# A change to a kernel

A Trainium2 kernel in raw Bass. Each change is traced through the code before it is run; then its result is given, and at the end why.

## The inputs

From the reference program:

~~~python
D_MODEL = 1024
BATCH = 1
SEQ = 1024
DEPTH = 1
DEC_BATCH = 8
DEC_SEQ = 1
PAST_LEN = 8192
PAGE_SIZE = 128
MLA_HEADS = 8
MLA_NOPE = 64
MLA_ROPE = 32
MLA_VDIM = 64
Q_LORA = 384
KV_LORA = 256
HG_HEADS = 4
HG_DK = 128
HG_DV = 128
HG_CHUNK = 32
MLA_WIDTH = MLA_HEADS * MLA_VDIM
HG_QK = HG_HEADS * HG_DK
HG_WIDTH = HG_HEADS * HG_DV
MIX_WIDTH = MLA_WIDTH + HG_WIDTH
OFF_CKV = Q_LORA
OFF_KR = OFF_CKV + KV_LORA
OFF_HG = OFF_KR + MLA_ROPE
IN_COLS = OFF_HG + 2 * HG_QK + 2 * HG_WIDTH
MEM_TOKENS = 256
MEM_HEADS = 4
MEM_HDIM = 128
D_FF = 2816
CONV_W = 3
Q_BLOCK = 128
ROPE_BASE = 10000.0
EPS = 1e-6
kernel_name = 'hybrid_mla_hgrn2_decode_step'
~~~

The reference program's inputs, by name, type and shape:

~~~text
x_prompt: float32 [1, 1024, 1024]
x_sample: float32 [8, 1, 1024]
mem_prompt: float32 [1, 256, 1024]
cache_ckv: float32 [1, 640, 128, 256]
cache_krope: float32 [1, 640, 128, 32]
page_table: int32 [8, 64]
cache_mem_k: float32 [1, 8, 256, 4, 128]
cache_mem_v: float32 [1, 8, 256, 4, 128]
state_hgrn: float32 [1, 8, 4, 128, 128]
state_conv: float32 [1, 8, 2, 2816]
norm_mix: float32 [1, 1024]
w_in: float32 [1, 1024, 2720]
norm_q: float32 [1, 384]
norm_kv: float32 [1, 256]
w_uq: float32 [1, 384, 8, 96]
w_uk: float32 [1, 256, 8, 64]
w_uv: float32 [1, 256, 8, 64]
hg_lb_raw: float32 [2, 512]
norm_hg: float32 [1, 128]
w_out: float32 [1, 1024, 1024]
norm_memx: float32 [1, 1024]
norm_mem: float32 [1, 1024]
w_mq: float32 [1, 1024, 4, 128]
w_mk: float32 [1, 1024, 4, 128]
w_mv: float32 [1, 1024, 4, 128]
w_mo: float32 [1, 4, 128, 1024]
norm_ffn: float32 [1, 1024]
w_up: float32 [1, 1024, 5632]
conv_w: float32 [1, 3, 2816]
conv_b: float32 [1, 2816]
w_down: float32 [1, 2816, 1024]
norm_final: float32 [1024]
~~~

## The kernel

This version passes the check below. Parts that the changes do not touch are left out, as marked.

~~~python
from contextlib import ExitStack
import numpy as np
import concourse.bass as bass
from concourse import mybir
ALU = mybir.AluOpType
ACT = mybir.ActivationFunctionType
AX = mybir.AxisListType.X
F32 = mybir.dt.float32
F32R = mybir.dt.float32r
I32 = mybir.dt.int32
U32 = mybir.dt.uint32
P = 128
D = 1024
KD = D // P
T = 1024
NT = T // P
NS = 8
TT = T + NS
NCH = 3
CH = TT // NCH
PAGE = 128
NPG = 64
H = 8
NOPE, ROPE, VD = 64, 32, 64
QK = NOPE + ROPE
QL, KVL = 384, 256
KQ, KV = QL // P, KVL // P
HG = 4
# ... lines 29 to 34 left out
MT = 256
# ... lines 36 to 43 left out
SCALE = float(QK) ** -0.5
MSCALE = float(P) ** -0.5
NEG = -1e30
GP = 16
NG = NPG // GP
# ... lines 49 to 52 left out
def build_program(nc, i, o):
    ctx = ExitStack()
    with ctx:
        top = [(nc.sbuf_base + 31) // 32 * 32]
        def at(name, shape, dt, off):
            return nc.alloc_sbuf_tensor_at(name, shape, dt, offset=off)
# ... lines 59 to 64 left out
        def place(start, end, *items):
            out = []
            for name, shape, dt in items:
                out.append(at(name, shape, dt, start))
                start += (size(shape) + 31) // 32 * 32
            assert start <= end, (items[-1][0], start - end)
            return out
        ident = keep("ident", [P, P])
        causal = keep("causal", [P, P])
        hmask = keep("hmask", [P, P], U32)
        ones = keep("ones", [P, P])
# ... lines 76 to 79 left out
        gains = keep("gains", [P, 56])
# ... lines 81 to 91 left out
        S0 = top[0]
        RB1 = keep("RB1", [P, TT])
        RB2 = keep("RB2", [P, TT])
        SQ = keep("SQ", [P, TT])
        SS = keep("SS", [P, TT])
        S1 = top[0]
        A0 = top[0]
        XH = keep("XH", [P, KD, TT], F32R)
        XL = keep("XL", [P, KD, TT], F32R)
        A1 = B0 = top[0]
        B1 = 229344
        PS = ctx.enter_context(nc.psum_tensor("PS", [P, 8, 512], F32))
        xstage = place(B0, B1, *[(f"xstage{n}", [P, D], F32) for n in range(4)])
        crow, cvrow, scrow = place(B0 + 4 * 4096, B1, ("crow", [54, P], F32), ("cvrow", [88, P], F32), ("scrow", [16, FF], F32))
        HGO, t1, v0, vtok = place(B0, B1, ("HGO", [P, HG, TT], F32), ("t1", [P, TT], F32), ("v0", [P, TT], F32), ("vtok", [P, NT, P], F32))
        t0, tqa, t2, ketok, U, Sst, AT, RM = place(
            B0 + (HG + 3) * TT * 4, B1, *[(n, [P, TT], F32) for n in ("t0", "tqa", "t2")], ("ketok", [P, NT, P], F32),
            ("U", [P, 4, 4, P], F32), ("Sst", [P, 17, P], F32), ("AT", [P, 2, 4, P], F32), ("RM", [P, P], F32))
        lbt, dec, smp = place(atail_at, atail_at + NF * 40, ("lbt", [P, 24], F32), ("dec", [P, 32], F32), ("smp", [P, 64], F32))
# ... lines 111 to 138 stand in the diff
        Ps = place(S0, S0 + 4128, *[(f"Ps{n}", [P, 512], F32) for n in range(2)])
        PTs = place(S0 + 2 * 4128, S0 + 3 * 4128, *[(f"PTs{n}", [P, 4, P], F32) for n in range(2)])
        dsm = at("dsm", [P, TT], F32, S0 + 4128)
# ... lines 142 to 171 left out
        def sem(name):
            return ctx.enter_context(nc.semaphore(name))
        psum_full = {"d": sem("dense_full"), "r": sem("rec_full")}
        freed = {n: sem(f"freed_{n}") for n in ("v", "s", "rv", "rs")}
# ... lines 176 to 179 left out
        hi_done, lo_done, sq_done, ss_done = sem("hi_done"), sem("lo_done"), sem("sq_done"), sem("ss_done")
        rstd_new, rstd_raw = sem("rstd_new"), sem("rstd_raw")
# ... lines 182 to 186 left out
        f_exp, f_den, f_rec, f_sig, f_new, f_log = [sem(n) for n in ("f_exp", "f_den", "f_rec", "f_sig", "f_new", "f_log")]
        b_new, b_exp, b_nexp, chain_new = [sem(n) for n in ("b_new", "b_exp", "b_nexp", "chain_new")]
        gate_new, g_exp, g_den, g_rec, qk_new = [sem(n) for n in ("gate_new", "g_exp", "g_den", "g_rec", "qk_new")]
        o_sq, o_ms, o_rstd = sem("o_sq"), sem("o_ms"), sem("o_rstd")
        os_ms, os_rstd, os_new = sem("os_ms"), sem("os_rstd"), sem("os_new")
        ones_set = sem("ones_set")
        wuk_in, qs_new, qz_new = sem("wuk_in"), sem("qs_new"), sem("qz_new")
        page_in = [sem(f"page_in{n}") for n in range(4)]
        part_zero, kr_turned, kp_turned, kp_used = [sem(n) for n in ("part_zero", "kr_turned", "kp_turned", "kp_used")]
        g_max, seq_w, seq_wd, seq_l, seq_o = sem("g_max"), sem("seq_w"), sem("seq_wd"), sem("seq_l"), sem("seq_o")
        c_new, c_exp, c_diff, c_fac, ls_new, lat_new = [sem(n) for n in ("c_new", "c_exp", "c_diff", "c_fac", "ls_new", "lat_new")]
        cat_hi, cat_lo = sem("cat_hi"), sem("cat_lo")
        mem_in, mk_out, mv_out = sem("mem_in"), sem("mk_out"), sem("mv_out")
        m_max, m_new, om_hi = sem("m_max"), sem("m_new"), sem("om_hi")
        sk_in, sv_in = [sem(f"sk_in{n}") for n in range(2)], sem("sv_in")
        qs_set, prod_done, s_max, s_exp, s_new2 = sem("qs_set"), sem("prod_done"), sem("s_max"), sem("s_exp"), sem("s_new2")
        ab_new, conv_new, conv_exp, act_new, act_hi, act_lo = [sem(n) for n in ("ab_new", "conv_new", "conv_exp", "act_new", "act_hi", "act_lo")]
        tail_out = sem("tail_out")
        y_out = [sem(f"y_out{n}") for n in range(4)]
# ... lines 206 to 212 stand in the diff
            before = [last_of[b] for b in banks if b in last_of]
            stream = "r" if by[0] == "r" else "d"
            nth[stream] += 1
            nth[by] += 1
            uses[key] = (nth[stream], banks, by, nth[by], before, stream)
            for b in banks:
                last_of[b] = (by, nth[by])
        dense_set = [0]
        def use_dense(key, by="v"):
            dense_set[0] ^= 1
            use(key, [3 * dense_set[0] + n for n in range(3)], by)
        def use_sums(key):
            use(key, [3 * (dense_set[0] ^ 1) + n for n in range(3)], "s")
        def use_stat(key):
            use(key, [6, 7], "s")
            use((key, "samples"), [6], "s")
        def full(eng, key):
            eng.wait_ge(psum_full[uses[key][5]], uses[key][0])
        def emptied(eng, key):
            eng.wait_ge(freed[uses[key][2]], uses[key][3])
        def bank(key, n=0):
            return PS[:, uses[key][1][n], :]
        def chunks(key, lo=0, hi=P, n=CH):
            b = uses[key][1]
            return PS[lo:hi, b[0]:b[0] + NCH, 0:n]
        def by3(ap):
            return ap.rearrange("p (c n) -> p c n", c=NCH)
        jobs, job_no = [], {}
        def job(name, k, pieces):
            job_no[name] = len(jobs)
            jobs.append((name, k, pieces))
        def cols(w, a, b):
            return w[:, a:b].rearrange("(k p) m -> p k m", p=P)
        w_in, w_uq = i["w_in"][0], i["w_uq"][0].rearrange("c h d -> c (h d)")
        w_uk, w_uv = i["w_uk"][0].rearrange("l h n -> l (h n)"), i["w_uv"][0].rearrange("l h n -> l (h n)")
        for h in range(HG):
# ... lines 249 to 263 stand in the diff
        w_mq, w_mk, w_mv = (i[n][0].rearrange("d h e -> d (h e)") for n in ("w_mq", "w_mk", "w_mv"))
        w_up, w_down = i["w_up"][0], i["w_down"][0]
        for c in range(KD):
            job(("out", c), KD, [(0, cols(w_out, c * P, c * P + P))])
# ... lines 268 to 292 left out
        hi_before, ss_before, a_, b_ = {}, {}, 0, 0
# ... lines 294 to 324 left out
        for h in range(HG):
            for name in ("f", "g", "q", "i"):
                use_dense((name, h))
# ... lines 328 to 353 stand in the diff
            use(("S", u), [2 * (h % 2)] if q < 4 else [2 * (h % 2), 2 * (h % 2) + 1], "s")
        plan_s(units[0]), plan_s(units[1])
        for n, u in enumerate(units):
# ... lines 357 to 456 left out
        def _(sp):
# ... lines 458 to 464 left out
            for name, n in (("norm_mix", 8), ("norm_memx", 8), ("norm_mem", 8), ("norm_ffn", 8), ("norm_final", 8),
                            ("norm_q", 3), ("norm_kv", 2), ("norm_hg", 1), ("hg_lb_raw", 8)):
                src = i[name] if name == "norm_final" else i[name].rearrange("a c -> (a c)")
                sp.dma_start(crow[row:row + n, :], src.rearrange("(k p) -> k p", p=P)).then_inc(consts_in, 16)
# ... lines 469 to 472 left out
            sp.dma_start(OTMP[0:GT, 0, 0:GP].bitcast(I32), i["page_table"].rearrange("b (g j) -> (b g) j", j=GP)).then_inc(consts_in, 16)
# ... lines 474 to 477 left out
            for j in range(2, len(jobs)):
                load_weight(sp, j)
                if j % 4 == 2 and 4 < j <= 4 * HG + 2:
                    h = j // 4 - 1
                    if h:
# ... lines 483 to 494 stand in the diff
                    for m in range(2):
                        sp.dma_start(mraw[m][:, :], i["mem_prompt"][0, m * P:m * P + P]).then_inc(mem_in, 16)
                if j == job_no[("mv", 3)]:
                    full(sp, ("mq", MH - 1))
                    for b in range(NS):
                        sp.dma_start(sV[b][:, :, :], i["cache_mem_v"][0, b].rearrange("(t p) h e -> p t (h e)", p=P)).then_inc(sv_in, 16)
# ... lines 501 to 507 stand in the diff
                emptied(sp, ("y", n, 0)), emptied(sp, ("y", n, 1))
# ... lines 509 to 516 left out
        def sequence_values(eng, step, b):
# ... lines 518 to 521 left out
            eng.tensor_tensor(Oacc[:, b, :], Og[:, 0, :], Og[:, 1, :], ALU.add).then_inc(seq_o, 1)
        @block.gpsimd
        def _(gp):
            steps = [0]
            def step(ins):
                steps[0] += 1
                ins.then_inc(pstep, 1)
                gp.wait_ge(pstep, steps[0])
            def split_weight(j):
# ... lines 531 to 534 left out
                hi, lo, raw = (r[j % 2][:, 0:k * P] for r in (whi, wlo, wraw))
# ... lines 536 to 558 left out
        def _(pe):
            def begin(key):
                for by, n in uses[key][4]:
                    pe.wait_ge(freed[by], n)
            def end(ins, stream="d"):
                ins.then_inc(psum_full[stream], 1)
            def dense(name, hi, lo, ready, n=CH, m=P, order=None, tile=lambda t: t, then=lambda t: None):
                j, k = job_no[name], jobs[job_no[name]][1]
                begin(name)
                pe.wait_ge(w_split, j + 1)
                wh, wl = wtile(whi, j), wtile(wlo, j)
                for t in order or range(k):
                    ready(t)
# ... lines 572 to 591 stand in the diff
                end(ins)
            def sample_sums(stage):
                key = ("stat_" + stage, "samples")
                begin(key)
                end(pe.matmul(bank(key)[:, 0:NS], ones[:, :], SS[:, T:TT], start=True, stop=True))
            def turn(key, tiles):
                begin(key)
                at_ = 0
                for tile in tiles:
                    w = tile.shape[0]
                    ins = pe.transpose(bank(key)[0:tile.shape[1], at_:at_ + w], tile, ident[0:w, 0:w])
                    at_ += w
                end(ins, uses[key][5])
# ... lines 605 to 617 left out
            def mix_ready(k):
# ... lines 619 to 678 left out
            def recurrence(h, slot):
# ... lines 680 to 709 left out
                elif slot == 29:
                    hg_sample_turn_out(h)
            for h in range(HG):
                for n, name in enumerate(("f", "g", "q", "i")):
                    dense((name, h), XH, XL, mix_ready, then=lambda t: recurrence(h - 1, 8 * n + t) if h
# ... lines 715 to 731 stand in the diff
                begin(key)
# ... lines 733 to 749 stand in the diff
                begin(key)
                w = (q + 1) * P
                for c0 in range(0, w, 512):
                    c1 = min(w, c0 + 512)
                    ins = pe.matmul(bank(key, c0 // 512)[:, 0:c1 - c0], qT[0:QK, h, q * P:q * P + P], kT[0:QK, h, c0:c1],
# ... lines 755 to 762 left out
            def attention_values(n, u):
# ... lines 764 to 766 left out
                for m in range(q + 1):
                    for hh in range(2):
# ... lines 769 to 771 left out
                        ins = pe.matmul(PS[r:r + 64, uses[key][1][0], 0:P], V[:, m, c:c + VD], PTr[hh][:, m, :],
                                        start=(m == 0), stop=(m == q), skip_group_check=True)
# ... lines 774 to 780 stand in the diff
                turn_probabilities(n, u)
# ... lines 782 to 796 left out
            def part_scores(g):
                begin(("pp", g, 0)), begin(("pp", g, 1))
                b, kr = g // NG, KRT[:, g % 2, :]
# ... lines 800 to 891 left out
            for h in range(MH):
                dense(("mq", h), BH, BL, lambda t: pe.wait_ge(lo_done, hi_before["memx"] + t + 1),
                      then=memory_turns if h == 1 else lambda t: None)
# ... lines 895 to 967 left out
            for kind, what in ffn_order():
                if kind == "up":
                    for name in ("a", "b"):
                        dense((name, what), BH, BL, lambda t: pe.wait_ge(lo_done, hi_before["ffn"] + t + 1),
                              then=lambda t: sample_sums("ffn") if (name, what, t) == ("b", 0, 0) else None)
# ... lines 973 to 987 left out
            for n in range(NT + 1):
                w = P if n < NT else NS
                for half in range(2):
                    key = ("y", n, half)
                    begin(key)
                    for k in range(4):
                        pe.wait_ge(hi_done, hi_before["final"] + 4 * half + k + 1)
# ... lines 995 to 997 left out
        def _(act):
            steps = [0]
            def step(ins):
                steps[0] += 1
                ins.then_inc(sstep, 1)
                act.wait_ge(sstep, steps[0])
            def rstd_rows(key, out, width):
                full(act, key)
                if key == "stat_mem":
                    src, var = bank(key)[:, 0:MT], SS[:, 0:MT]
                else:
                    src, var, = chunks(key), by3(SS[:, :])
                    out = by3(out)
                act.activation(var, src, ACT.Identity, bias=eps[:, 0:1], scale=1.0 / width)
                step(act.activation(out, src, ACT.Ln, bias=eps[:, 0:1], scale=1.0 / width))
                act.activation(out, out, ACT.Exp, scale=-0.5).then_inc(freed["s"], 1)
            def rstd_columns(stage, out, width):
                key = "stat_" + stage
                full(act, key)
                b = uses[key][1][0]
                act.activation(SS[:, 0:T], PS[:, b:b + 2, :].rearrange("p b n -> p (b n)"), ACT.Identity, bias=eps[:, 0:1], scale=1.0 / width).then_inc(freed["s"], 1)
                key = (key, "samples")
                full(act, key)
                act.activation(SS[:, T:TT], bank(key)[:, 0:NS], ACT.Identity, bias=eps[:, 0:1], scale=1.0 / width).then_inc(freed["s"], 1)
                emptied(act, key)
                step(act.activation(out, SS[:, :], ACT.Ln))
                act.activation(out, out, ACT.Exp, scale=-0.5).then_inc(rstd_raw, 1)
            def rstd(out, src, width, done):
                step(act.activation(out, src, ACT.Ln, bias=eps[0:out.shape[0], 0:1], scale=1.0 / width))
                act.activation(out, out, ACT.Exp, scale=-0.5).then_inc(done, 1)
            def split_and_square(stage, gain, src, hi, ready, n):
                for k in range(n):
                    ready(k)
                    act.activation(hi[:, k, :], src[:, k, :], ACT.Copy, scale=gains[:, gain + k:gain + k + 1]).then_inc(hi_done, 1)
                    if k:
                        if k > 1:
                            act.wait_ge(ss_done, ss_before[stage] + k - 1)
                        act.activation(SQ[:, 0:src.shape[2]], src[:, k, :], ACT.Square).then_inc(sq_done, 1)
                    else:
                        act.activation(SS[:, 0:src.shape[2]], src[:, k, :], ACT.Square).then_inc(sq_done, 1)
# ... lines 1038 to 1078 left out
            for h in range(HG + 1):
# ... lines 1080 to 1100 left out
                if here:
                    act.wait_ge(f_new, h + 1)
                    act.activation(t2[:, 0:T], t0[:, 0:T], ACT.Ln).then_inc(f_log, 1)
                    act.wait_ge(g_raw, h + 1)
                    act.activation(v0[:, :], HGO[:, h, :], ACT.Exp, scale=-1.0).then_inc(g_exp, 1)
                if h:
                    update_out(r, 1, 2), update_out(r, 1, 3)
                if here:
                    act.wait_ge(b_new, h + 1)
                    act.activation(t2[:, 0:T], t0[:, 0:T], ACT.Exp).then_inc(b_exp, 1)
                    act.activation(t0[:, 0:T], t0[:, 0:T], ACT.Exp, scale=-1.0).then_inc(b_nexp, 1)
# ... lines 1112 to 1115 left out
                if here:
                    if h:
# ... lines 1118 to 1157 stand in the diff
                act.wait_ge(p_max, n + 1)
# ... lines 1159 to 1161 left out
                act.activation(Pr[n % 2][:, 0:w], PS[:, b0:b0 + 2, :].rearrange("p b k -> p (b k)")[:, 0:w], ACT.Exp,
                               bias=small[:, 96 + n % 4:97 + n % 4], accum_out=small[:, 100 + n % 4:101 + n % 4]).then_inc(freed["s"], 1)
            emptied(act, "ckvs")
            exp_scores(0, units[0])
            exp_scores(1, units[1])
# ... lines 1167 to 1172 stand in the diff
                act.activation(PTr[n % 2][:, 0:m, :].rearrange("p m q -> p (m q)"), bank(("pt", u, 0))[:, 0:m * P], ACT.Copy).then_inc(freed["s"], 1)
                if n + 2 < len(units):
                    exp_scores(n + 2, units[n + 2])
# ... lines 1176 to 1184 stand in the diff
                act.activation(out, src, ACT.Copy).then_inc(freed["s"], 1)
            for n in (0, 2):
                copy_out(("wk", n), wukT[0:NOPE, 2 * n:2 * n + 2, :].rearrange("p h l -> p (h l)"), bank(("wk", n))[0:NOPE, :])
# ... lines 1188 to 1190 left out
            def group_exp(g):
# ... lines 1192 to 1194 left out
                act.activation(Ps[g % 2][:, :].rearrange("p (t r c) -> p r t c", t=4, r=4),
                               bank(("ps", g)).rearrange("p (r t c) -> p r t c", t=4, r=4), ACT.Exp, bias=nmax[:, g:g + 1], accum_out=lsum[:, g:g + 1])\
                   .then_inc(freed["s"], 1)
            def sequence_weights(b):
# ... lines 1199 to 1202 left out
                act.activation(wgt, nmax[:, NG * b:NG * b + NG], ACT.Exp, bias=nmS[:, b:b + 1], scale=-1.0).then_inc(seq_wd, 1)
# ... lines 1204 to 1224 left out
            for n in range(KD):
# ... lines 1226 to 1228 left out
                src = MO[:, t, :] if t < 4 else HGO[:, t - 4, :]
# ... lines 1230 to 1303 left out
        def _(ve):
            steps = [0]
            def step(ins):
                steps[0] += 1
                ins.then_inc(vstep, 1)
                ve.wait_ge(vstep, steps[0])
# ... lines 1310 to 1316 left out
            def take_now(ins, by="v"):
                take(ins, by)
                ve.wait_ge(freed[by], taken[by])
# ... lines 1320 to 1345 left out
            split_no, added = [0], [0]
            def split_and_sum(gain, src, hi, lo, n, before=lambda k: None):
                w = src.shape[2]
                for k in range(n):
                    before(k)
                    split_no[0] += 1
                    ve.wait_ge(hi_done, split_no[0])
                    if lo is not None:
                        ve.scalar_tensor_tensor(out=lo[:, k, :], in0=src[:, k, :], scalar=gains[:, gain + k:gain + k + 1],
                                                in1=hi[:, k, :], op0=ALU.mult, op1=ALU.subtract).then_inc(lo_done, 1)
                    ve.wait_ge(sq_done, split_no[0])
                    if k:
                        if k > 1:
                            ve.wait_ge(ss_done, added[0])
                        added[0] += 1
                        ve.tensor_tensor(SS[:, 0:w], SS[:, 0:w], SQ[:, 0:w], ALU.add).then_inc(ss_done, 1)
# ... lines 1362 to 1367 left out
            def refine(key, r, w=TT):
                if (key, "samples") in uses:
                    raw[0] += 1
                    ve.wait_ge(rstd_raw, raw[0])
                else:
                    emptied(ve, key)
                var, r = SS[:, 0:w], r[:, 0:w]
                step(ve.scalar_tensor_tensor(out=var, in0=var, scalar=-0.5, in1=r, op0=ALU.mult, op1=ALU.mult))
                step(ve.tensor_tensor(var, var, r, ALU.mult))
                ve.scalar_tensor_tensor(out=r, in0=var, scalar=1.5, in1=r, op0=ALU.add, op1=ALU.mult).then_inc(rstd_new, 1)
                refined[0] += 1
                ve.wait_ge(rstd_new, refined[0])
            refined = [0]
            def scaled(key, out, r):
                full(ve, key)
                take_now(ve.tensor_tensor(by3(out), chunks(key), by3(r), ALU.mult))
# ... lines 1384 to 1467 left out
            def hg_sample_out(h):
# ... lines 1469 to 1475 left out
                ve.tensor_reduce(OTMP[0:NS, 2, 0:1], OTMP[0:NS, 1, :], AX, ALU.add).then_inc(os_ms, 1)
# ... lines 1477 to 1485 left out
            for h in range(HG + 1):
                r, here = h - 1, h < HG
                if h:
                    scaled(("i", r), v0[:, :], RB1[:, :])
                    hg_scores(r, 0)
                    hg_scores(r, 1)
                if here:
                    scaled(("f", h), t0[:, :], RB1[:, :])
# ... lines 1494 to 1500 stand in the diff
                    hg_sample_states(r)
# ... lines 1502 to 1506 left out
                if here:
                    hg_inputs(h)
# ... lines 1509 to 1515 stand in the diff
                    hg_denominator(h, v0, g_exp, g_den)
                    hg_sums(h)
                if h:
                    hg_chain(r, 1)
                    hg_sample_out(r)
# ... lines 1521 to 1526 stand in the diff
                if here:
# ... lines 1528 to 1530 left out
                if here:
# ... lines 1532 to 1573 stand in the diff
            def softmax_max(n, u):
# ... lines 1575 to 1692 left out
            for n in range(KD):
                t = (n + 4) % KD
                src = MO[:, t, :] if t < 4 else HGO[:, t - 4, :]
                ve.wait_ge(cat_hi, n + 1)
                ve.tensor_tensor(CLo[:, t, :], src, CHi[:, t, :], ALU.subtract).then_inc(cat_lo, 1)
            def residual(name):
                def add(k):
# ... lines 1700 to 1835 left out
    ins, outs = {}, {}
    for name, a in arrays.items():
        ins[name] = nc.dram_tensor(f"in_{name}_dram", a.shape, mybir.dt.from_np(a.dtype), kind="ExternalInput").ap()
# ... lines 1839 to 1843 left out
~~~

## The check

Each version is built for the chip and then run in the instruction-level simulator with its race detector on. The run must end, and the outputs must be finite and agree with the reference within bounds. A version can fail by a data race, a semaphore race, a deadlock, NaN or inf, wrong values, a read of memory that it has not written, or a refusal by the build. The simulator fills memory that was never written with NaN and refuses most reads of bytes that still belong to an earlier tile. The race detector takes semaphore waits and drains, with what follows from them, as order. Queue order serves between TensorE's matmuls and transposes, except in the row-tile case below; on another engine it does not order a compute instruction's write after an earlier compute instruction's read, whatever the distance. It also counts as data races, when nothing orders them, two engines on one PSUM bank and 32-partition quadrant, reads included; two matmuls from different row tiles of one tiling mode into one bank and quadrant; and two Pool instructions in which different Q7 cores both read or both write the same 16 partitions, the cores being counted from each operand's start partition. A wait on an engine's compute instruction covers its earlier compute instructions. Most reads of SBUF or PSUM bytes last written under another tensor's name are refused, padding included.

## Change 1, to the kernel above

~~~diff
--- before.py
+++ after.py
@@ -111,28 +111,31 @@
         tq = [tqa, SQ]
         SB = at("SB", [P, NS, P], F32, S0 + 4128)
         OTMP = at("OTMP", [P, NS, P], F32, S0 + 3 * 4128)
-        (ckvT, trig, cqr, cqh, cql) = place(
-            B0 + HG * TT * 4, B1, ("ckvT", [P, KV, TT], F32), ("trig", [P, TT], F32),
-            ("cqr", [P, KQ, TT], F32), ("cqh", [P, KQ, TT], F32R), ("cql", [P, KQ, TT], F32R))
+        (cqr, ckvT, trig, cqh, cql) = place(
+            B0 + HG * TT * 4, B1, ("cqr", [P, KQ, TT], F32), ("ckvT", [P, KV, TT], F32), ("trig", [P, TT], F32),
+            ("cqh", [P, KQ, TT], F32R), ("cql", [P, KQ, TT], F32R))
         R1 = B0 + HG * TT * 4
-        Q0 = R1 + KV * TT * 4 + TT * 4
-        V, ckh, ckl = place(Q0, B1, ("V", [P, NT, 512], F32), ("ckh", [P, KV, TT], F32R),
-                               ("ckl", [P, KV, TT], F32R))
-        ckvo, kro = place(Q0 + 16384, B1, ("ckvo", [P, NT + 1, KVL], F32), ("kro", [P, NT + 1, ROPE], F32))
-        MO, PT1 = place(Q0 + 16384, B1, ("MO", [P, 4, TT], F32), ("PT1", [P, NT, P], F32))
+        Q0 = R1 + KQ * TT * 4
+        ckh, ckl0 = place(R1, Q0, ("ckh", [P, KV, TT], F32R), ("ckl0", [P, TT], F32R))
         Pr = place(R1, Q0, *[(f"Pr{n}", [P, T], F32) for n in range(2)])
         PT0, = place(R1 + KV * TT * 4, Q0, ("PT0", [P, NT, P], F32))
+        MO, V, PT1 = place(Q0, B1, ("MO", [P, 4, TT], F32), ("V", [P, NT, 512], F32), ("PT1", [P, NT, P], F32))
+        V1 = Q0 + 4 * TT * 4
+        kro, ckvos = place(V1 + 16384, B1, ("kro", [P, NT + 1, ROPE], F32), ("ckvos", [NS, KVL], F32))
+        ckvo, = place(S0, S0 + 2 * 4128, ("ckvo", [P, NT, KVL], F32))
         PTr = [PT0, PT1]
         qT, kT = place(A0, A1, ("qT", [P, H, TT], F32), ("kT", [P, H, TT], F32))
+        cos4, sin4, ropeA = (at(n, [P, TT], F32, A0 + (H + 4 + k) * TT * 4) for k, n in enumerate(("cos4", "sin4", "ropeA")))
+        ckl1 = at("ckl1", [P, TT], F32R, A0 + (2 * H - 1) * TT * 4)
+        ropeB, ckl = RB1, [ckl0, ckl1]
         wuv = at("wuv", [P, KV, 512], F32, S0 + 3 * 4128)
         wuk = at("wuk", [P, KV, 512], F32, S0 + 2 * 4128)
         rc0, rk0, rc1, rk1, rc2, rk2, Oacc, qlat, qr, sel32 = place(
             A0, A1, *[x for n in range(3) for x in ((f"rc{n}", [P, GP, KVL], F32), (f"rk{n}", [P, GP, ROPE], F32))],
             ("Oacc", [P, NS, KVL], F32), ("qlat", [P, KV, NS, H], F32), ("qr", [P, NS, H], F32), ("sel32", [P, 32], F32))
-        pieces, qlatR, rc3, rk3 = place(R1, Q0 + 16384, ("pieces", [P, 4, 512], F32), ("qlatR", [P, 2 * KV * 2, NS, H], F32),
-                                      ("rc3", [P, GP, KVL], F32), ("rk3", [P, GP, ROPE], F32))
+        pieces, qlatR, rk3 = place(R1, Q0, ("pieces", [P, 4, 512], F32), ("qlatR", [P, 2 * KV * 2, NS, H], F32), ("rk3", [P, GP, ROPE], F32))
+        rc3, Og = place(V1, B1, ("rc3", [P, GP, KVL], F32), ("Og", [P, NG, KVL], F32))
         rc, rk = [rc0, rc1, rc2, rc3], [rk0, rk1, rk2, rk3]
-        Og, = place(Q0 + 16384 + 4 * TT * 4, B1, ("Og", [P, NG, KVL], F32))
         KPT = at("KPT", [P, KSLOTS, 1024], F32, W0)
         KRT = at("KRT", [P, 2, 512], F32, W0 + KSLOTS * 4096)
         wukT = at("wukT", [P, H, KVL], F32, R1)
@@ -206,7 +209,7 @@
         cs_out = sem("cs_out")
         trig_in, wuv_in, ckv_out, kr_out = sem("trig_in"), sem("wuv_in"), sem("ckv_out"), sem("kr_out")
         kv_sq, kv_sum, kv_new, kv_hi, kv_lo, krT_new = [sem(n) for n in ("kv_sq", "kv_sum", "kv_new", "kv_hi", "kv_lo", "krT_new")]
-        trigq_new, q_new, krk_new = sem("trigq_new"), sem("q_new"), sem("krk_new")
+        trig4_in, cq_new, q_new, krk_new = sem("trig4_in"), sem("cq_new"), sem("q_new"), sem("krk_new")
         p_max, p_new = sem("p_max"), sem("p_new")
         uses, nth, last_of = {}, {"d": 0, "r": 0, "v": 0, "s": 0, "rv": 0, "rs": 0}, {}
         def use(key, banks, by):
@@ -249,15 +252,18 @@
             for n, name in enumerate(("f", "g", "q", "i")):
                 base = OFF_HG + {"q": 0, "f": 512, "i": 1024, "g": 1536}[name] + h * P
                 job((name, h), KD, [(0, cols(w_in, base, base + P))])
+        for c in range(KQ):
+            job(("cq", c), KD, [(0, cols(w_in, c * P, (c + 1) * P))])
         for c in range(KV):
             job(("ckv", c), KD, [(0, cols(w_in, OFF_CKV + c * P, OFF_CKV + (c + 1) * P))])
         job("kr", KD, [(0, cols(w_in, OFF_KR - NOPE, OFF_KR + ROPE)), (96, cols(w_in, OFF_KR + 16, OFF_KR + 32)),
                        (112, cols(w_in, OFF_KR, OFF_KR + 16))])
-        for c in range(KQ):
-            job(("cq", c), KD, [(0, cols(w_in, c * P, (c + 1) * P))])
-        for h in range(H):
-            job(("uq", h), KQ, [(0, cols(w_uq, h * QK, h * QK + QK)), (96, cols(w_uq, h * QK + 80, h * QK + 96)),
-                                (112, cols(w_uq, h * QK + 64, h * QK + 80))])
+        for p2 in range(H // 2):
+            job(("un", p2), KQ, [(64 * n, cols(w_uq, h * QK, h * QK + NOPE)) for n, h in enumerate((2 * p2, 2 * p2 + 1))])
+        for g in range(2):
+            at64 = [h * QK + NOPE for h in range(4 * g, 4 * g + 4)]
+            job(("ur", g), KQ, [(32 * n, cols(w_uq, a, a + 32)) for n, a in enumerate(at64)])
+            job(("us", g), KQ, [(32 * n + 16 * m, cols(w_uq, a + 16 - 16 * m, a + 32 - 16 * m)) for n, a in enumerate(at64) for m in range(2)])
         for p2 in range(H // 2):
             job(("uk", p2), KV, [(0, cols(w_uk, p2 * P, p2 * P + P))])
         w_out, w_mo = i["w_out"][0], i["w_mo"][0].rearrange("h e d -> (h e) d")
@@ -328,26 +334,25 @@
                 if (name, h) == ("f", 0):
                     use_stat("stat_mix")
             plan_recurrence(h)
-        for c in range(KV):
-            use_dense(("ckv", c))
+        for name in (("cq", 0), ("cq", 1), ("cq", 2), ("ckv", 0)):
+            use_dense(name)
+        use_stat("stat_q")
+        use_dense(("ckv", 1))
         use_dense("kr")
-        use_dense(("cq", 0))
-        use_dense(("cq", 1))
-        use_dense("stat_kv", "s")
-        use_dense(("cq", 2))
-        for h in range(H):
-            use_dense(("uq", h))
-            if h == 0:
-                use_sums("stat_q")
-        for n in range(NT):
-            use(("v", n), [6 + n % 2], "s")
+        use(("stat_kv"), [6, 7], "s")
+        use_dense(("un", 0), "s")
+        use(("stat_kv", "samples"), [6], "s")
+        for p2 in range(1, H // 2):
+            use_dense(("un", p2), "s")
+        for g in range(2):
+            use_dense(("ur", g)), use_dense(("us", g))
         for p2 in range(H // 2):
             use_dense(("uk", p2), "s")
-        for n in range(0, NT, 2):
-            use(("ckvo", n), [6], "v")
-        use("kro", [7], "s")
-        use("ckvs", [6], "v")
-        use("krs", [7], "s")
+        rows_out = [("ckvo", 0), ("ckvo", 2), ("ckvo", 4), ("ckvo", 6), "kro", "ckvs", "krs"]
+        for n in range(NT):
+            use(("v", n), [6], "s")
+            if n < len(rows_out):
+                use(rows_out[n], [7], "s" if rows_out[n] in ("kro", "krs") else "v")
         units = [(q, h) for q in range(NT) for h in range(H)]
         def plan_s(u):
             q, h = u
@@ -483,12 +488,11 @@
                         sp.wait_ge(sb_out, 16 * h)
                         full(sp, ("so", h - 1, 1))
                     sp.dma_start(SB[:, :, :], i["state_hgrn"][0, :, h].rearrange("b k v -> k b v")).then_inc(sb_in, 16)
-                if j == job_no[("cq", 2)]:
+                if j == job_no["kr"]:
                     full(sp, ("o", HG - 1, 1))
                     sp.dma_start(trig[0:64, :], i["trig"]).then_inc(trig_in, 16)
                 if j == job_no[("uk", H // 2 - 1)]:
-                    full(sp, ("uq", H - 1))
-                    sp.wait_ge(q_new, H)
+                    sp.wait_ge(rstd_new, 3)
                     sp.dma_start(wuk[:, :, :], cols(w_uk, 0, H * NOPE)).then_inc(wuk_in, 16)
                 if j == job_no[("mq", 0)]:
                     full(sp, ("out", KD - 1))
@@ -501,7 +505,12 @@
                         if b >= 2:
                             emptied(sp, ("qb", b - 2))
                         sp.dma_start(sK[b % 2][:, :, :], i["cache_mem_k"][0, b].rearrange("(t p) h e -> p t (h e)", p=P)).then_inc(sk_in[b % 2], 16)
-                if j == job_no[("uq", 2)]:
+                if j == job_no[("un", 3)]:
+                    full(sp, "kr")
+                    for r in range(4):
+                        sp.dma_start(cos4[32 * r:32 * r + 32, :], i["trig"][0:32, :]).then_inc(trig4_in, 16)
+                        sp.dma_start(sin4[32 * r:32 * r + 32, :], i["trig"][32:64, :]).then_inc(trig4_in, 16)
+                if j == job_no[("us", 1)]:
                     sp.wait_ge(rstd_new, 3)
                     sp.dma_start(wuv[:, :, :], cols(w_uv, 0, H * VD)).then_inc(wuv_in, 16)
             for n in range(NT + 1):
@@ -572,20 +581,19 @@
                     first, last = (order or range(k))[0], (order or range(k))[-1]
                     for c in range(len(uses[name][1])):
                         out, s = bank(name, c)[0:m, 0:n], slice(c * n, c * n + n)
+                        low = lo[t][:, s] if isinstance(lo, list) else lo[:, tile(t), s]
                         pe.matmul(out, wh[:, t, 0:m], hi[:, tile(t), s], start=(t == first), stop=False)
-                        pe.matmul(out, wh[:, t, 0:m], lo[:, tile(t), s], start=False, stop=False)
+                        pe.matmul(out, wh[:, t, 0:m], low, start=False, stop=False)
                         ins = pe.matmul(out, wl[:, t, 0:m], hi[:, tile(t), s], start=False, stop=(t == last))
                     if t == last:
                         end(ins)
                     then(t)
-            def column_sums(key, src):
-                begin(key)
-                for c in range(NCH):
-                    ins = pe.matmul(bank(key, c)[:, 0:CH], ones[:, :], src[:, c * CH:c * CH + CH], start=True, stop=True)
-                end(ins)
             def prompt_sums(stage):
                 key = "stat_" + stage
-                pe.wait_ge(ss_done, ss_before[stage] + KD - 1)
+                if stage == "kv":
+                    pe.wait_ge(kv_sum, 1)
+                else:
+                    pe.wait_ge(ss_done, ss_before[stage] + (KQ if stage == "q" else KD) - 1)
                 begin(key)
                 for c in range(2):
                     ins = pe.matmul(bank(key, c), ones[:, :], SS[:, c * 512:c * 512 + 512], start=True, stop=True)
@@ -715,17 +723,19 @@
                           else sample_sums("mix") if (name, t) == ("g", 0) else None)
                     if (name, h) == ("f", 0):
                         prompt_sums("mix")
-            for n, name in enumerate((("ckv", 0), ("ckv", 1), "kr", ("cq", 0))):
+            for n, name in enumerate((("cq", 0), ("cq", 1), ("cq", 2), ("ckv", 0))):
                 dense(name, XH, XL, mix_ready, then=lambda t: recurrence(HG - 1, 8 * n + t))
-            dense(("cq", 1), XH, XL, mix_ready)
-            pe.wait_ge(kv_sum, 1)
-            column_sums("stat_kv", SS)
-            dense(("cq", 2), XH, XL, mix_ready)
-            for h in range(H):
-                dense(("uq", h), cqh, cql, lambda t: pe.wait_ge(lo_done, hi_before["q"] + t + 1))
-                if h == 0:
-                    pe.wait_ge(ss_done, ss_before["q"] + KQ - 1)
-                    column_sums("stat_q", SS)
+            dense(("ckv", 1), XH, XL, mix_ready, then=lambda t: prompt_sums("q") if t == 2 else sample_sums("q") if t == 4 else None)
+            dense("kr", XH, XL, mix_ready)
+            def q_ready(t):
+                pe.wait_ge(lo_done, hi_before["q"] + t + 1)
+            for p2 in range(H // 2):
+                dense(("un", p2), cqh, cql, q_ready, then=lambda t: prompt_sums("kv") if (p2, t) == (0, 0) else sample_sums("kv") if (p2, t) == (1, 0) else None)
+            for g in range(2):
+                dense(("ur", g), cqh, cql, q_ready)
+                dense(("us", g), cqh, cql, q_ready)
+            for p2 in range(H // 2):
+                dense(("uk", p2), ckh, ckl, lambda t: pe.wait_ge(kv_lo, t + 1))
             pe.wait_ge(wuv_in, 16)
             for n in range(NT):
                 key = ("v", n)
@@ -733,17 +743,18 @@
                 for c in range(KV):
                     ins = pe.matmul(bank(key), ckvT[:, c, n * P:n * P + P], wuv[:, c, :], start=(c == 0), stop=(c == KV - 1))
                 end(ins)
-            for p2 in range(H // 2):
-                dense(("uk", p2), ckh, ckl, lambda t: pe.wait_ge(kv_lo, t + 1))
-            for n in range(0, NT, 2):
-                turn(("ckvo", n), [ckvT[:, c, m * P:m * P + P] for m in (n, n + 1) for c in range(KV)])
-            begin("kro")
-            for n in range(NT):
-                ins = pe.transpose(bank("kro")[:, n * ROPE:n * ROPE + ROPE], trig[96:P, n * P:n * P + P], ident[96:P, 96:P])
-            end(ins)
-            turn("ckvs", [ckvT[:, c, T:TT] for c in range(KV)])
-            begin("krs")
-            end(pe.transpose(bank("krs")[0:NS, 0:ROPE], trig[96:P, T:TT], ident[96:P, 96:P]))
+                if n < 4:
+                    turn(("ckvo", 2 * n), [ckvT[:, c, m * P:m * P + P] for m in (2 * n, 2 * n + 1) for c in range(KV)])
+                elif n == 4:
+                    begin("kro")
+                    for m in range(NT):
+                        ins = pe.transpose(bank("kro")[:, m * ROPE:m * ROPE + ROPE], trig[96:P, m * P:m * P + P], ident[96:P, 96:P])
+                    end(ins)
+                elif n == 5:
+                    turn("ckvs", [ckvT[:, c, T:TT] for c in range(KV)])
+                elif n == 6:
+                    begin("krs")
+                    end(pe.transpose(bank("krs")[0:NS, 0:ROPE], trig[96:P, T:TT], ident[96:P, 96:P]))
             def attention_scores(u):
                 q, h = u
                 key = ("S", u)
@@ -774,7 +785,7 @@
                 end(ins)
             emptied(pe, ("uk", H // 2 - 1))
             pe.wait_ge(krk_new, 1)
-            pe.wait_ge(q_new, H)
+            pe.wait_ge(q_new, 2)
             attention_scores(units[0])
             attention_scores(units[1])
             for n, u in enumerate(units):
@@ -1118,40 +1129,63 @@
                         full(act, ("o", r, 1))
                     reciprocal_seed(tq[(h + 1) % 2][:, :], v0[:, :], g_den, g_rec, h + 1)
             emptied(act, ("sot", HG - 1))
-            for c in range(KV):
-                emptied(act, ("ckv", c))
-                act.activation((SS, SQ)[c][:, :], ckvT[:, c, :], ACT.Square).then_inc(kv_sq, 1)
+            act.activation(SS[:, :], cqr[:, 0, :], ACT.Square).then_inc(sq_done, 1)
+            act.activation(SQ[:, :], cqr[:, 1, :], ACT.Square).then_inc(sq_done, 1)
+            act.wait_ge(ss_done, ss_before["q"] + 1)
+            act.activation(SQ[:, :], cqr[:, 2, :], ACT.Square).then_inc(sq_done, 1)
+            act.wait_ge(ss_done, ss_before["q"] + 2)
+            emptied(act, ("ckv", 0))
+            act.activation(SQ[:, :], ckvT[:, 0, :], ACT.Square).then_inc(kv_sq, 1)
             act.wait_ge(sb_out, 16 * HG)
             act.wait_ge(hst_out, 16 * HG)
-            rstd_rows("stat_kv", RB2[:, :], KVL)
+            rstd_columns("q", RB2[:, :], QL)
             act.wait_ge(rstd_new, 2)
-            split_and_square("q", 40, cqr, cqh, lambda k: emptied(act, ("cq", k)), KQ)
-            rstd_rows("stat_q", RB1[:, :], QL)
-            act.wait_ge(krT_new, 1)
-            for h in range(H):
-                ins = act.activation(kT[NOPE:QK, h, :], trig[96:P, :], ACT.Copy)
-            ins.then_inc(krk_new, 1)
-            full(act, ("uq", H - 1))
-            for c in range(KV):
-                act.activation(ckh[:, c, :], ckvT[:, c, :], ACT.Copy).then_inc(kv_hi, 1)
-            for n in range(NT):
-                full(act, ("v", n))
-                act.activation(V[:, n, :], bank(("v", n)), ACT.Copy).then_inc(freed["s"], 1)
-            for p2 in range(H // 2):
+            emptied(act, ("ckv", 1))
+            act.activation(SS[:, :], ckvT[:, 1, :], ACT.Square).then_inc(kv_sq, 1)
+            for k in range(KQ):
+                act.wait_ge(cq_new, k + 1)
+                act.activation(cqh[:, k, :], cqr[:, k, :], ACT.Copy, scale=gains[:, 40 + k:41 + k]).then_inc(hi_done, 1)
+            rstd_columns("kv", RB2[:, :], KVL)
+            def nope_out(p2):
+                key = ("un", p2)
+                full(act, key)
+                act.activation(by3(qT[0:NOPE, 2 * p2, :]), chunks(key, 0, 64), ACT.Copy, scale=SCALE)
+                act.activation(by3(qT[0:NOPE, 2 * p2 + 1, :]), chunks(key, 64, P), ACT.Copy, scale=SCALE).then_inc(freed["s"], 1)
+            def rope_keys(heads):
+                for h in heads:
+                    ins = act.activation(kT[NOPE:QK, h, :], trig[96:P, :], ACT.Copy)
+                return ins
+            def keys_out(p2):
                 key = ("uk", p2)
                 full(act, key)
                 act.activation(by3(kT[0:NOPE, 2 * p2, :]), chunks(key, 0, 64), ACT.Copy)
                 act.activation(by3(kT[0:NOPE, 2 * p2 + 1, :]), chunks(key, 64, P), ACT.Copy).then_inc(freed["s"], 1)
-            full(act, "kro")
-            act.activation(kro[:, 0:NT, :].rearrange("p n r -> p (n r)"), bank("kro")[:, 0:NT * ROPE], ACT.Copy).then_inc(freed["s"], 1)
-            full(act, "krs")
-            act.activation(kro[0:NS, NT, :], bank("krs")[0:NS, 0:ROPE], ACT.Copy).then_inc(freed["s"], 1)
+            for p2 in range(H // 2):
+                nope_out(p2)
+            for c in range(KV):
+                act.wait_ge(kv_new, c + 1)
+                act.activation(ckh[:, c, :], ckvT[:, c, :], ACT.Copy).then_inc(kv_hi, 1)
+            act.wait_ge(krT_new, 1)
+            rope_keys(range(4))
+            keys_out(0), keys_out(1)
+            act.wait_ge(q_new, 2)
+            keys_out(2), keys_out(3)
+            rope_keys(range(4, H)).then_inc(krk_new, 1)
+            for n in range(NT):
+                full(act, ("v", n))
+                act.activation(V[:, n, :], bank(("v", n)), ACT.Copy).then_inc(freed["s"], 1)
+                if n == 4:
+                    full(act, "kro")
+                    act.activation(kro[:, 0:NT, :].rearrange("p n r -> p (n r)"), bank("kro")[:, 0:NT * ROPE], ACT.Copy).then_inc(freed["s"], 1)
+                if n == 6:
+                    full(act, "krs")
+                    act.activation(kro[0:NS, NT, :], bank("krs")[0:NS, 0:ROPE], ACT.Copy).then_inc(freed["s"], 1)
             emptied(act, "krs")
             act.dma_start(o["krope_prompt"][0, 0].rearrange("(n p) r -> p n r", p=P), kro[:, 0:NT, :]).then_inc(kr_out, 16)
             act.dma_start(o["krope_sample"][0, :, 0], kro[0:NS, NT, :]).then_inc(kr_out, 16)
             emptied(act, "ckvs")
-            act.dma_start(o["ckv_prompt"][0, 0].rearrange("(n p) l -> p n l", p=P), ckvo[:, 0:NT, :]).then_inc(ckv_out, 16)
-            act.dma_start(o["ckv_sample"][0, :, 0], ckvo[0:NS, NT, :]).then_inc(ckv_out, 16)
+            act.dma_start(o["ckv_prompt"][0, 0].rearrange("(n p) l -> p n l", p=P), ckvo[:, :, :]).then_inc(ckv_out, 16)
+            act.dma_start(o["ckv_sample"][0, :, 0], ckvos[:, :]).then_inc(ckv_out, 16)
             def exp_scores(n, u):
                 q, h = u
                 w = (q + 1) * P
@@ -1167,6 +1201,9 @@
             for n, u in enumerate(units):
                 q, h = u
                 m = min(q + 1, 4)
+                if n == 1:
+                    act.wait_ge(kr_out, 32)
+                    act.wait_ge(ckv_out, 32)
                 full(act, ("pt", u, 0))
                 if n >= 2:
                     full(act, ("po", units[n - 2][0], units[n - 2][1] // 2))
@@ -1176,9 +1213,6 @@
                 if h % 2:
                     key = ("po", q, h // 2)
                     full(act, key)
-                    if n == 1:
-                        act.wait_ge(kr_out, 32)
-                        act.wait_ge(ckv_out, 32)
                     act.activation(MO[:, h // 2, q * P:q * P + P], bank(key)[:, 0:P], ACT.Copy).then_inc(freed["s"], 1)
             def copy_out(key, out, src):
                 full(act, key)
@@ -1494,7 +1528,7 @@
                     ve.tensor_copy(smp[:, 0:1], t0[:, 0:1]).then_inc(f_raw, 1)
                     hg_denominator(h, t0, f_exp, f_den)
                 else:
-                    scaled(("ckv", 0), ckvT[:, 0, :], RB1[:, :])
+                    scaled(("cq", 0), cqr[:, 0, :], RB1[:, :])
                 if h:
                     hg_sample_rows(r)
                     hg_chain(r, 0)
@@ -1509,7 +1543,7 @@
                     scaled(("g", h), HGO[:, h, :], RB1[:, :])
                     ve.tensor_copy(smp[:, 1:2], HGO[:, h, 0:1]).then_inc(g_raw, 1)
                 else:
-                    scaled(("ckv", 1), ckvT[:, 1, :], RB1[:, :])
+                    scaled(("cq", 1), cqr[:, 1, :], RB1[:, :])
                 if h:
                     hg_gated(r, 0)
                 if here:
@@ -1521,6 +1555,8 @@
                     hg_mean_square(r, 1)
                 if here:
                     scaled(("q", h), tq[h % 2][:, :], RB1[:, :])
+                else:
+                    scaled(("cq", 2), cqr[:, 2, :], RB1[:, :])
                 if h:
                     hg_norm(r, 1)
                     hg_sample_norm(r)
@@ -1532,42 +1568,59 @@
                     hg_gate(h)
                 if h:
                     hg_sample_gated(r)
+            base = split_no[0]
+            split_no[0] += KQ
+            for k in range(1, KQ):
+                ve.wait_ge(sq_done, base + k + 1)
+                if k > 1:
+                    ve.wait_ge(ss_done, added[0])
+                added[0] += 1
+                ve.tensor_tensor(SS[:, :], SS[:, :], SQ[:, :], ALU.add).then_inc(ss_done, 1)
+            scaled(("ckv", 0), ckvT[:, 0, :], RB1[:, :])
+            refine("stat_q", RB2)
+            for k in range(KQ):
+                ve.tensor_tensor(cqr[:, k, :], cqr[:, k, :], RB2[:, :], ALU.mult).then_inc(cq_new, 1)
+            scaled(("ckv", 1), ckvT[:, 1, :], RB1[:, :])
+            ve.wait_ge(cq_new, KQ)
+            for k in range(KQ):
+                ve.wait_ge(hi_done, base + k + 1)
+                ve.scalar_tensor_tensor(out=cql[:, k, :], in0=cqr[:, k, :], scalar=gains[:, 40 + k:41 + k], in1=cqh[:, k, :],
+                                        op0=ALU.mult, op1=ALU.subtract).then_inc(lo_done, 1)
+            ve.wait_ge(kv_sq, 2)
+            ve.tensor_tensor(SS[:, :], SS[:, :], SQ[:, :], ALU.add).then_inc(kv_sum, 1)
             full(ve, "kr")
             ve.wait_ge(trig_in, 16)
             ve.tensor_tensor(by3(trig[96:P, :]), chunks("kr", 64, 96), by3(trig[0:32, :]), ALU.mult)
+            ve.wait_ge(lo_done, hi_before["q"] + KQ)
             take_now(ve.tensor_tensor(by3(cqr[96:P, 2, :]), chunks("kr", 96, P), by3(trig[32:64, :]), ALU.mult))
             step(ve.tensor_tensor(trig[96:P, :], trig[96:P, :], cqr[96:P, 2, :], ALU.add))
             ve.tensor_tensor(trig[96:P, :], trig[96:P, :], RB1[96:P, :], ALU.mult).then_inc(krT_new, 1)
-            scaled(("cq", 0), cqr[:, 0, :], RB1[:, :])
-            ve.wait_ge(kv_sq, 2)
-            ve.tensor_tensor(SS[:, :], SS[:, :], SQ[:, :], ALU.add).then_inc(kv_sum, 1)
-            scaled(("cq", 1), cqr[:, 1, :], RB1[:, :])
             refine("stat_kv", RB2)
             for c in range(KV):
                 ve.scalar_tensor_tensor(out=ckvT[:, c, :], in0=ckvT[:, c, :], scalar=gains[:, 43 + c:44 + c], in1=RB2[:, :],
                                         op0=ALU.mult, op1=ALU.mult).then_inc(kv_new, 1)
-            scaled(("cq", 2), cqr[:, 2, :], RB1[:, :])
-            split_and_sum(40, cqr, cqh, cql, KQ)
-            refine("stat_q", RB1)
-            step(ve.scalar_tensor_tensor(out=trig[0:64, :], in0=trig[0:64, :], scalar=SCALE, in1=RB1[0:64, :], op0=ALU.mult, op1=ALU.mult))
-            for h in range(H):
-                key = ("uq", h)
-                full(ve, key)
-                ve.scalar_tensor_tensor(out=by3(qT[0:64, h, :]), in0=chunks(key, 0, 64), scalar=SCALE, in1=by3(RB1[0:64, :]),
-                                        op0=ALU.mult, op1=ALU.mult)
-                ve.tensor_tensor(by3(qT[64:96, h, :]), chunks(key, 64, 96), by3(trig[0:32, :]), ALU.mult)
-                take_now(ve.tensor_tensor(by3(SQ[64:96, :]), chunks(key, 96, P), by3(trig[32:64, :]), ALU.mult))
-                ve.tensor_tensor(qT[64:96, h, :], qT[64:96, h, :], SQ[64:96, :], ALU.add).then_inc(q_new, 1)
-                ve.wait_ge(q_new, h + 1)
             for c in range(KV):
                 ve.wait_ge(kv_hi, c + 1)
-                ve.tensor_tensor(ckl[:, c, :], ckvT[:, c, :], ckh[:, c, :], ALU.subtract).then_inc(kv_lo, 1)
+                ve.tensor_tensor(ckl[c][:, :], ckvT[:, c, :], ckh[:, c, :], ALU.subtract).then_inc(kv_lo, 1)
+            ve.wait_ge(trig4_in, 8 * 16)
+            ve.wait_ge(krT_new, 1)
+            for g in range(2):
+                for name, trigs, out in (("ur", cos4, ropeA), ("us", sin4, ropeB)):
+                    full(ve, (name, g))
+                    take_now(ve.scalar_tensor_tensor(out=by3(out[:, :]), in0=chunks((name, g)), scalar=SCALE, in1=by3(trigs[:, :]),
+                                                     op0=ALU.mult, op1=ALU.mult))
+                for n in range(4):
+                    r = slice(32 * n, 32 * n + 32)
+                    ins = ve.tensor_tensor(qT[64:96, 4 * g + n, :], ropeA[r, :], ropeB[r, :], ALU.add)
+                ins.then_inc(q_new, 1)
+                ve.wait_ge(q_new, g + 1)
             for n in range(0, NT, 2):
                 key = ("ckvo", n)
                 full(ve, key)
                 take(ve.tensor_copy(ckvo[:, n:n + 2, :].rearrange("p n l -> p (n l)"), bank(key)))
             full(ve, "ckvs")
-            take_now(ve.tensor_copy(ckvo[0:NS, NT, :], bank("ckvs")[0:NS, 0:KVL]))
+            take_now(ve.tensor_copy(ckvos[:, :], bank("ckvs")[0:NS, 0:KVL]))
+            emptied(ve, ("un", H // 2 - 1))
             ve.tensor_copy(small[:, 0:16].rearrange("p (c b) -> p c b", c=KV), ckvT[:, :, T:TT])
             ve.tensor_copy(small[96:P, 16:24], trig[96:P, T:TT])
             step(ve.tensor_copy(small[0:QK, 24:88].rearrange("p (h b) -> p h b", h=H), qT[0:QK, :, T:TT]))
~~~

### Trace

1. Hunks in order.
- Layout: `cqr` moves to R1, `ckvT` and `trig` behind it; `Q0 = R1 + KQ*TT*4`; new places for `ckh`, `ckl0`, `ckl1`, `V`, `MO`, `kro`, `ckvos`, `ckvo` (over RB1/RB2), `cos4`, `sin4`, `ropeA` (over kT heads 4 to 6), `ropeB = RB1`; `rc3`, `rk3` move.
- Semaphores: `trigq_new` out; `trig4_in`, `cq_new` in.
- Jobs: `cq` first; `uq` replaced by `un`, `ur`, `us`.
- Bank plan: new `use` order, with `stat_q` and `stat_kv` on banks 6 and 7, `un` by "s", `rows_out` on bank 7.
- SP: trig, wuk, trig4 and wuv loads get new triggers.
- PE: list lows, `prompt_sums`/`sample_sums` for q and kv, new dense order, turns interleaved with V.
- ACT: squares, `rstd_columns` for q and kv, `nope_out`, `keys_out`, `rope_keys`, moved output waits.
- VE: `cq` tiles in the last recurrence trip, then q statistics, kr, kv, rope, row copies.

2. Space. One TT row is 4128 bytes. The `cqr` group is 3+2+1+3+3 = 12 rows, as before. `ckh` + `ckl0` is 3 rows = 12384, exactly Q0-R1. `pieces` 8192 + `qlatR` 2048 + `rk3` 2048 = 12288, below 12384. `MO`, `V`, `PT1`: 16512+16384+4096 = 36992 past Q0; the old layout ended at the same 36992. `rc3` + `Og` from V1: 16512+16384+4096, the same. `ckvo` is 8192 in 8256. Nothing exceeds its limits.

3. Does `cqr` in R1 clobber recurrence data? Row 0 is `t1`, row 1 `v0`, row 2 `vtok`. The first two took `ckvT` at the same moments before. `scaled(("cq", 2), ...)` comes after `hg_mean_square(r, 1)`, which works on the second output half; the PE reads of `vtok` precede that half. The bodies are left out, but the printed order gives no fault.

4. ACT's first square reads `cqr[:, 0, :]` with no `emptied` on `cq`. It follows `emptied(act, ("sot", HG - 1))`. That release comes from VE's `hg_sample_gated(r)`, which follows PE's `hg_sample_turn_out` at slot 29 and is the last call of that trip, behind all three `cq` evacuations. That chain supplies the order.

5. Overlays on kT. Heads 4 to 7 are rows 12 to 15 of A0, holding `cos4`, `sin4`, `ropeA`, `ckl1`. SP writes `cos4` after `full(sp, "kr")`, the last dense job over XH/XL. ACT writes heads 4 to 7 only after `act.wait_ge(q_new, 2)`, and head 7 only after `full(act, ("uk", 3))`, when PE has read `ckl1`. Both hold.

6. `ropeB` and `ckvo` over RB1/RB2. VE waits `krT_new` before `ropeB`. It waits `q_new` 2 before `ckvo`, and its RB2 reads are covered through `kv_new` to `kv_hi`. `ropeA[r]` and `ropeB[r]` start in one quadrant, so the pair that the Trainium skill's Vector-engine page warns about does not arise.

7. PE counts, stream "d". Plan: cq0, cq1, cq2, ckv0, stat_q, its samples, ckv1, kr, stat_kv, un0, stat_kv samples, un1. PE ends: stat_q inside ckv1 at t=2, samples at t=4, then ckv1; kr; stat_kv inside un0 at t=0, un0 at t=2; samples inside un1 at t=0; un1. The two orders agree, so every `full` refers to the right matmul.

8. The same check for freed["s"], incremented by ACT. For q, the plan has stat_q then samples with no "s" use between; `rstd_columns("q", ...)` increments in that order. For kv, let b be the count before it. The plan reads
`use(("stat_kv"), [6, 7], "s")`, giving b+1;
`use_dense(("un", 0), "s")`, giving b+2;
`use(("stat_kv", "samples"), [6], "s")`, giving b+3.
`use` stores `nth[by]` after `nth[by] += 1`, so these numbers are what `emptied` demands.

9. What does ACT do? `rstd_columns("kv", RB2[:, :], KVL)`: full stat_kv, the Identity activation increments to b+1. Full on the samples, the second Identity increments to b+2. Then `emptied(act, key)`, where key is now `("stat_kv", "samples")`, performs `wait_ge(freed["s"], b+3)`. The increment to b+3 would come from `nope_out(0)`, which follows on the same ACT queue.

10. Can anyone else supply that increment? VE takes with by="v" in the dense stream; recurrence uses have their own `rv` and `rs`; every printed increment of `freed["s"]` is an ACT one. Could b already be one too high? The q pair is planned and incremented alike, and the "s" uses before it are stat_mix, untouched; a surplus there would make the earlier `emptied` waits pass early. Nothing in the diff adds one: the removed `rstd_rows` calls left with their uses. The squares and `cqh` copies increment `sq_done` and `hi_done` only.

11. Does the run reach this point? ACT needs the kv samples, hence un1's t=0. un1 shares its set with kr. VE empties kr after `lo_done`, which comes from `cqh`, written by ACT before `rstd_columns("kv")`. `kv_sum` comes from `kv_sq` 2, also before it. PE's sample `begin` waits for stat_kv's b+1, already given. So ACT gets to the wait and stops at b+2. VE then waits in `refine("stat_kv", RB2)` for `rstd_raw`, SP for `rstd_new` 3, and PE at un2 for un0 to be freed (b+2 already satisfies that) and soon at un3 or later.

12. Correction on PE: its `begin(("un", 2))` may pass at b+2 although un0 has not been read, since the samples' increment supplies the number. PE could then overwrite un0's banks. That is a secondary consequence of the same miscount; ACT never reads un0, because it is blocked in front of `nope_out(0)`, and the overwrite alone is PE after PE, in queue order.

13. The remaining V and row turns: bank 7 `rows_out` entries match ACT's n==4 and n==6 copies, kro after v4 and krs after v6, so those "s" counts agree. They are not reached.

14. Weighing: layouts, overlays and PE order hold on the printed lines. The planned order stat_kv, un0, samples against ACT's order stat_kv, samples, un0 makes ACT wait for its own later increment, on every schedule. The forecast is a deadlock at `emptied(act, key)` inside `rstd_columns("kv", ...)`.

Verdict before the run: it deadlocks (chance of passing: 4 in 100).

### Result

The version deadlocked.

~~~text
DeadlockException: Deadlock detected!
simulate(): machine quiescent with 26 timeline(s) still parked — deadlock:
  core 0 I-16920: parked on SemWait { wait: SyncWait { sync_type: semaphore, id: 103, ant_name: Some("freed_s"), wait_mode: sem_ge_imm, wait_value: Some(16), wait_reg: None }, receive_overhead_ns: 8 }
  core 0 I-19201: parked on SemWait { wait: SyncWait { sync_type: semaphore, id: 121, ant_name: Some("rstd_raw"), wait_mode: sem_ge_imm, wait_value: Some(3), wait_reg: None }, receive_overhead_ns: 7 }
[cut]
~~~

## Trying a fix

Steps 8 and 9 found it: I-16920 is ACT's `freed_s` wait for 16, with `("un", 0)` holding 15; I-19201, VE's `rstd_raw` wait for 3, follows. The sample sums must precede `("un", 0)` in both plan and PE end order, as `rstd_columns` already reads.

~~~diff
--- before.py
+++ after.py
@@ -340,7 +340,6 @@
         use_dense(("ckv", 1))
         use_dense("kr")
-        use(("stat_kv"), [6, 7], "s")
+        use_stat("stat_kv")
         use_dense(("un", 0), "s")
-        use(("stat_kv", "samples"), [6], "s")
         for p2 in range(1, H // 2):
             use_dense(("un", p2), "s")
@@ -731,5 +730,5 @@
                 pe.wait_ge(lo_done, hi_before["q"] + t + 1)
             for p2 in range(H // 2):
-                dense(("un", p2), cqh, cql, q_ready, then=lambda t: prompt_sums("kv") if (p2, t) == (0, 0) else sample_sums("kv") if (p2, t) == (1, 0) else None)
+                dense(("un", p2), cqh, cql, q_ready, then=lambda t: prompt_sums("kv") if (p2, t) == (0, 0) else sample_sums("kv") if (p2, t) == (0, 1) else None)
             for g in range(2):
                 dense(("ur", g), cqh, cql, q_ready)
~~~

PE now ends stat_kv, its samples and un0 at t = 0, 1 and 2, the planned order, and ACT frees them as 14, 15 and 16. PE waits inside un0 only for ACT's first Identity, which needs nothing from un0's end, so no new cycle forms. Banks 6 and 7 are apart from un0's, and no space total moves. The remaining risk is a fault in the rope, overlay or row-output code that never ran. Chance of passing: 82 in 100.

The patched version passed the check.

The run confirms that the deadlock is gone and that no second fault was hidden behind it; the patched version was not run on a chip. The patch cures the fault: a release number of `("un", 0)` now means that ACT has read it. PE's wait for ACT's first `stat_kv` read now stands inside `("un", 0)` after t = 1; the change had put it inside `("un", 1)`. The try's "only" is too strong: inside `("un", 0)` PE also waits for `lo_done` and `kv_sum`, which VE gives without needing anything from `("un", 0)`. Its "must" is too strict: `("un", 0)` in front of both sums in the plan, on PE and on ACT would agree as well (not run). The try states that I-16920 is ACT's wait; the message names no engine. PE's `begin(("un", 3))` is parked on `freed_s` too, so 14, 15 and 16 are likely, not shown.

## Why change 1 failed

The rule comes from the code: `use` numbers releases in plan order, so a number stands for its own use only if the consuming engine releases in that order. Before the change `stat_kv` was one use without samples, and `rstd_rows` did not wait for its own release, so no other "s" use could fall between.

A chip would hang too, since the sequencer would wait on a count that its own later instruction supplies (not run).

The trace in hindsight. The forecast was right. Steps 8 and 9 decided it. Step 10 is false in 'the "s" uses before it are stat_mix, untouched': with only two `stat_mix` and two `stat_q` releases, b would be 4 and the waits 7 or 8. The printed 16 gives b = 13, or 12 if it is PE's wait, so eight or nine further releases lie in left-out lines. The argument survives, being relative to b. The last sentence of step 10 is also false as written: the two `ckvT` squares increment `kv_sq`; none of these touches `freed["s"]`. Step 11 says PE waits at un2, and step 12 rightly corrects that. Its SP wait for `rstd_new` 3 is doubtful: the weight slots go by `j % 2` and PE never runs un3, so SP is likely held earlier, in `load_weight` for `("us", 1)`, whose body is left out. Steps 3 and 4 rested partly on left-out bodies; the patched version, with those layout lines unchanged, passed.

To carry over. When a change adds or moves a use or a release, write the planned release numbers beside the consuming engine's increments in program order. A wait must not need an increment that only a later instruction on the same engine supplies.
